# A change to a kernel

A Trainium2 kernel in Tile for eight cores. Each change is traced through the code before it is run; then its result is given, and at the end why.

## The inputs

From the reference program:

~~~python
D_MODEL = 1024
BATCH = 1
SEQ = 512
DEPTH = 2
N_MIXERS = 2
N_HGRN_LAYERS = (DEPTH + 1) // 2
N_ATTN_LAYERS = DEPTH // 2
HGRN_EXPAND = 128
HGRN_HEADS = D_MODEL // HGRN_EXPAND
HGRN_HEAD_K = HGRN_EXPAND
HGRN_HEAD_V = D_MODEL // HGRN_HEADS
HGRN_CHUNK = 32
ATTN_HEAD_DIM = 64
ATTN_HEADS = D_MODEL // (2 * ATTN_HEAD_DIM)
ATTN_BLOCK = 128
ROPE_THETA = 10000.0
MOE_GROUPS = 4
MOE_EXPERTS_PER_GROUP = 8
MOE_EXPERTS = MOE_GROUPS * MOE_EXPERTS_PER_GROUP
MOE_TOP_K = 2
MOE_FF = D_MODEL // 2
MOE_BLOCK = 256
DEEPNORM_ALPHA = (2 * DEPTH) ** 0.25
DEEPNORM_BETA = (8 * DEPTH) ** -0.25
NORM_EPS = 1e-5
kernel_name = "hybrid_hgrn2_diffattn_hmoe_deepnorm"
_drawn_inputs = setup_float32
def setup_float32(seed: int = 0) -> dict:
    key = jax.random.key(0)
    ks = jax.random.split(key, 24)
    D, F, E = D_MODEL, MOE_FF, MOE_EXPERTS
    nrm = lambda k, shape, s: jax.random.normal(k, shape, jnp.float32) * s
    hgrn_w_in = nrm(ks[6], (N_HGRN_LAYERS, D, 4 * D), D ** -0.5)
    hgrn_w_in = hgrn_w_in.at[:, :, 2 * D:3 * D].multiply(DEEPNORM_BETA)
    attn_w_in = nrm(ks[10], (N_ATTN_LAYERS, D, 3 * D), D ** -0.5)
    attn_w_in = attn_w_in.at[:, :, 2 * D:].multiply(DEEPNORM_BETA)
    return {
        "x": nrm(ks[0], (BATCH, SEQ, D), 1.0),
        "c": nrm(ks[1], (BATCH, D), 1.0),
        "ada_w": nrm(ks[2], (DEPTH, D, 6 * D), 0.5 * D ** -0.5),
        "ada_b": nrm(ks[3], (DEPTH, 6 * D), 0.02),
        "ln_g": 1.0 + nrm(ks[4], (DEPTH, 2, D), 0.02),
        "ln_b": nrm(ks[5], (DEPTH, 2, D), 0.02),
        "hgrn_w_in": hgrn_w_in,
        "hgrn_w_out": nrm(ks[7], (N_HGRN_LAYERS, D, D), DEEPNORM_BETA * D ** -0.5),
        "hgrn_lb": nrm(ks[8], (N_HGRN_LAYERS, HGRN_HEADS * HGRN_HEAD_K), 0.5),
        "hgrn_norm_w": 1.0 + nrm(ks[9], (N_HGRN_LAYERS, HGRN_HEAD_V), 0.02),
        "attn_w_in": attn_w_in,
        "attn_w_out": nrm(ks[11], (N_ATTN_LAYERS, D, D), DEEPNORM_BETA * D ** -0.5),
        "attn_lambda": nrm(ks[12], (N_ATTN_LAYERS, 4, ATTN_HEAD_DIM), 0.1),
        "attn_subln_w": 1.0 + nrm(ks[13], (N_ATTN_LAYERS, 2 * ATTN_HEAD_DIM), 0.02),
        "router_g_w": nrm(ks[14], (DEPTH, D, MOE_GROUPS), D ** -0.5),
        "router_g_b": nrm(ks[15], (DEPTH, MOE_GROUPS), 0.01),
        "router_e_w": nrm(ks[16], (DEPTH, D, E), D ** -0.5),
        "router_e_b": nrm(ks[17], (DEPTH, E), 0.01),
        "moe_w1": nrm(ks[18], (DEPTH, E, D, F), D ** -0.5),
        "moe_w3": nrm(ks[19], (DEPTH, E, D, F), D ** -0.5),
        "moe_w2": nrm(ks[20], (DEPTH, E, F, D), DEEPNORM_BETA * F ** -0.5),
    }
def setup_float32(seed=0):
    import zlib
    import numpy as np
    out = dict(_drawn_inputs(seed))
    spreads = {}
    factors = {'ada_b': 4.767,
     'hgrn_norm_w': 146.846,
     'attn_lambda': 8.0,
     'attn_subln_w': 110.116,
     'router_g_b': 198.155,
     'router_e_b': 168.593}
    for name, (base, spread) in spreads.items():
        noise = np.random.default_rng([zlib.crc32(name.encode()), seed]).standard_normal(out[name].shape)
        drawn = base * np.exp(spread * noise) if base else spread * noise
        out[name] = __import__('jax').numpy.asarray(drawn.astype(out[name].dtype))
    for name, factor in factors.items():
        out[name] = (out[name] * factor).astype(out[name].dtype)
    return out
def setup_inputs():
    return {k: jnp.asarray(v).astype(jnp.bfloat16) for k, v in setup_float32(0).items()}
~~~

## The kernel

This version passes the check below. Parts that the changes do not touch are left out, as marked.

~~~python
import math
import numpy as np
import ml_dtypes
from concourse import mybir
import concourse.bass as bass
from concourse.dve_ops import TENSOR_MUL_SAT
from concourse.kernels.custom_comms.mesh import tile_mesh_allgather_device, tile_mesh_alltoall_device
AF = mybir.ActivationFunctionType
ALU = mybir.AluOpType
AX = mybir.AxisListType
BF = mybir.dt.bfloat16
F32 = mybir.dt.float32
# ... lines 13 to 21 left out
def input_shard_spec():
    A = ("core_a", "core_b", "hbm")
    F4 = ("core_a", "core_b")
    return {"c": (None, A), "ada_w": (None, A, None),
            "moe_w1": (None, None, None, F4), "moe_w3": (None, None, None, F4),
            "moe_w2": (None, None, F4, None)}
def _consts():
# ... lines 29 to 36 left out
    add("ident", np.eye(128))
# ... lines 38 to 59 left out
def kernel(tc, ins, outs):
# ... lines 61 to 63 left out
    _body(tc, ins, outs, order)
def _body(tc, ins, outs, order):
    nc = tc.nc
    V, S_, T, GP = nc.vector, nc.scalar, nc.tensor, nc.gpsimd
# ... lines 68 to 73 left out
    with tc.sbuf_pool(name="sb", bufs=1) as sb, tc.sbuf_pool(name="ex", bufs=4) as ex:
        pid = nc.partition_id()
# ... lines 76 to 79 left out
        ident = C("ident")
# ... lines 81 to 97 left out
        awin = sb.tile([128, 8, 3, 128], BF, name="awin")
# ... lines 99 to 110 left out
        def bc(v, n=64):
            return v.unsqueeze(2).to_broadcast([128, 8, n])
        ewt = {}
        eslice = bass.ds
        paced, depth = [], [2]
# ... lines 116 to 118 left out
        V.memset(epsT[:], EPS)
        def pdma(out, in_, probe):
            if len(paced) >= depth[0]:
                j = len(paced) % 64
                nc.sync.dma_start(out=junk[:, j:j + 1], in_=paced[-depth[0]])
            nc.sync.dma_start(out=out, in_=in_)
            paced.append(probe)
        def gate(ap):
            nc.sync.dma_start(out=(junk if ap.dtype == BF else junk32)[0:1, 0:1], in_=ap)
        def bcast_ag(cc, k, out, in_, pat, **kw):
            return cc.remote_dma_broadcast_einops(out, in_, remote_sem=cc.sems[k], repeat=pat, **kw)
        def load_up(i, g):
            h4 = (pid & 1) * 4
            w1 = ex.tile([128, 4, 8, 128], BF, name="w1")
            w3 = ex.tile([128, 4, 8, 128], BF, name="w3")
            w2 = ex.tile([128, 4, 1024], BF, name="w2")
            ewt[i, g] = (w1, w3, w2)
            for a in range(0, 4, 2):
                e = bass.ds(h4 + (g * 8 + a), 2)
                pdma(w1[:, a:a + 2, :, :].rearrange("p e k f -> p e (k f)"), ins["moe_w1"][i, e, :, :].rearrange("e (p k) f -> p e (k f)", p=128), w1[0:1, a, 0, 0:1])
                pdma(w3[:, a:a + 2, :, :].rearrange("p e k f -> p e (k f)"), ins["moe_w3"][i, e, :, :].rearrange("e (p k) f -> p e (k f)", p=128), w3[0:1, a, 0, 0:1])
        def load_down(i, g):
            h4 = (pid & 1) * 4
            w2 = ewt[i, g][2]
            for a in range(0, 4, 2):
                e = bass.ds(h4 + (g * 8 + a), 2)
                pdma(w2[:, a:a + 2, :], ins["moe_w2"][i, e, :, :].rearrange("e f d -> f e d"), w2[0:1, a, 0:1])
        HV = []
        def half(r, dt):
            if dt == 0:
                HV.append((sb.tile([128, 8, 64], BF, name="rbf", tag="rbf"), sb.tile([128, 8, 64], BF, name="sqb", tag="sqb")))
            if dt % 4 == 3:
# ... lines 151 to 154 left out
        def warm(ps, n, tag="warm", bufs=1):
            wp = ps.tile([128, 512], F32, name="warm", tag=tag, bufs=bufs)[:, 0:256]
            for _ in range(n):
                T.matmul(wp, ident, consts[:, 0:256], start=True, stop=True)
        with tc.sbuf_pool(name="hpo", bufs=1) as ho:
# ... lines 160 to 163 left out
            with tc.sbuf_pool(name="ip", bufs=1) as ip:
                c_sb = ip.tile([128, 1], BF, name="c_sb")
                nc.sync.dma_start(out=c_sb[:], in_=ins["c"][0, :].rearrange("(p o) -> p o", o=1))
                nc.scalar.dma_start(out=consts[:, 0:NC0], in_=cdram[:, 0:NC0])
                aw = {}
                def load_aw(i, a):
                    aw[i, a] = ho.tile([128, 2048], BF, name="aw", tag="aw", bufs=3)
                    nc.sync.dma_start(out=aw[i, a][:], in_=ins["ada_w"][i, :, a * 2048:(a + 1) * 2048])
                load_aw(0, 0)
                vecB = ip.tile([96, 128], BF, name="vecB")
                nc.sync.dma_start(out=vecB[:], in_=ins["ada_b"][:, :].rearrange("i (t p) -> (i t) p", p=128))
                x_sb = ex.tile([128, 4, 1024], BF, name="x_sb", tag="w2")
                for q in range(4):
                    nc.sync.dma_start(out=x_sb[:, q, :], in_=ins["x"][0, q * 128:(q + 1) * 128, :])
# ... lines 178 to 185 left out
                V.tensor_tensor(cond[:, 1:2], cf[:], cond[:, 0:1], op=ALU.subtract)
                def modpart(mps, lhs, out):
# ... lines 188 to 192 left out
                    S_.copy(hi[:, :n], p[:, :n, 0])
# ... lines 194 to 199 left out
                warm(ps, 8, "pj", 3)
                modpart(ps, std(0, 0), mA[:])
                tile_mesh_allgather_device(tc, mAall[:], mA[:], "R p f -> S p R f", replica_groups=G)
                for s in (1, 0, 2, 3):
                    if s == 1:
                        gate(mA[0:1, 0:1])
                    nc.sync.dma_start(out=win[:, :, s, :], in_=ins["hgrn_w_in"][0, :, bass.ds(pid * 128 + s * 1024, 128)].rearrange("(k p) f -> p k f", p=128))
                nc.sync.dma_start(out=consts[:, NC0:], in_=cdram[:, NC0:])
                vecA = ip.tile([66, 128], BF, name="vecA")
                nc.sync.dma_start(out=vecA[64:65, :], in_=ins["hgrn_norm_w"][:, :])
                nc.sync.dma_start(out=vecA[65:66, :], in_=ins["attn_subln_w"][:, :])
                nc.sync.dma_start(out=vecA[0:32, :], in_=ins["ln_g"][:, :, :].rearrange("i j (t p) -> (i j t) p", p=128))
                nc.sync.dma_start(out=vecA[32:64, :], in_=ins["ln_b"][:, :, :].rearrange("i j (t p) -> (i j t) p", p=128))
                load_aw(0, 1)
                load_aw(0, 2)
                nc.sync.dma_start(out=slotid[:], in_=sdram[:, :])
                def load_small(i):
                    nc.sync.dma_start(out=vKb[:, i, 0:2, :], in_=ins["ada_b"][i, 3072:5120].rearrange("(c p k) -> p c k", c=2, p=128))
                    nc.sync.dma_start(out=vKb[:, i, 2, :], in_=ins["ln_g"][i, 0, :].rearrange("(p k) -> p k", p=128))
                    nc.sync.dma_start(out=vKb[:, i, 3, :], in_=ins["ln_b"][i, 0, :].rearrange("(p k) -> p k", p=128))
                    nc.sync.dma_start(out=wrb[i][:, :, 0:4], in_=ins["router_g_w"][i, :, :].rearrange("(k p) f -> p k f", p=128))
                    nc.sync.dma_start(out=wrb[i][:, :, 8:40], in_=ins["router_e_w"][i, :, :].rearrange("(k p) f -> p k f", p=128))
                    nc.sync.dma_start(out=rb[i][:, 0:4], in_=ins["router_g_b"][i:i + 1, :].partition_broadcast(64))
                    nc.sync.dma_start(out=rb[i][:, 8:40], in_=ins["router_e_b"][i:i + 1, :].partition_broadcast(64))
                load_small(0)
                load_small(1)
                xp = [ps.tile([128, 2, 512], BF, name="xtp", tag=("xtp", "xtp", "oT", "modp")[a], bufs=(2, 2, 1, 1)[a]) for a in range(4)]
                vB = sb.tile([128, 96], F32, name="vB")
                pv2 = ps.tile([128, 96], BF, name="pv2", tag="pv")
                T.transpose(pv2[:], vecB[:], ident[0:96, 0:96])
                for q in range(4):
                    for dt in range(8):
                        T.transpose(xp[dt // 2][:, dt % 2, q * 128:(q + 1) * 128], x_sb[:, q, dt * 128:(dt + 1) * 128], ident)
                V.tensor_copy(vB[:], pv2[:])
                V.tensor_reduce(mod[:, 0:16], mAall[:].rearrange("p r f -> p f r"), axis=AX.X, op=ALU.add)
                V.tensor_tensor(mod[:, 0:16], mod[:, 0:16], vB[:, 0:16], op=ALU.add)
                V.tensor_scalar(mod[:, 8:16], mod[:, 8:16], 1.0, None, op0=ALU.add)
                for dt in range(8):
                    xv = xp[dt // 2][:, dt % 2, :]
                    if dt in (2, 5, 7):
                        S_.activation(hT[:, dt, :], xv, AF.Identity, bias=mod[:, dt:dt + 1], scale=mod[:, 8 + dt:9 + dt])
# ... lines 241 to 248 left out
                warm(ps, 4, "pj", 3)
# ... lines 250 to 253 left out
                S_.activation(KK[:], zp[:], AF.Sigmoid, scale=-1.0)
                for a in range(4):
                    V.tensor_scalar(xoA[:, 2 * a:2 * a + 2, :], xp[a][:, :, bass.ds(pid * 64, 64)], ALPHA, None, op0=ALU.mult)
                qp = proj(0)
                qb = ho.tile([128, 512], BF, name="qb", tag="qb")
                S_.copy(qb[:], qp[:])
# ... lines 260 to 266 left out
                S_.copy(vb[:], vp[:])
# ... lines 268 to 273 left out
                V.tensor_tensor(ad[:], pd[:], ident.unsqueeze(1).to_broadcast([128, 4, 128]), op=ALU.mult)
                pv = ps.tile([128, 66], BF, name="pv", tag="pv")
                T.transpose(pv[:], vecA[:], ident[0:66, 0:66])
                S_.copy(vA[:], pv[:])
                gp_ = proj(3)
                gs = ho.tile([128, 512], F32, name="gs", tag="gs")
                S_.activation(gs[:], gp_[:], AF.Sigmoid)
                gw = ho.tile([128, 512], F32, name="gw", tag="gw")
                S_.activation(gw[:], gp_[:], AF.Identity, scale=vA[:, 64:65])
# ... lines 283 to 287 left out
                def finish_mod_v(i):
                    if i == 0:
                        V.tensor_reduce(mBs[:, 0:48], mB0all[:].rearrange("p r f -> p f r"), axis=AX.X, op=ALU.add)
                        return
                    V.tensor_reduce(mBs[:, 48:112], mB1l[0][:].rearrange("p r f -> p f r"), axis=AX.X, op=ALU.add)
# ... lines 293 to 318 left out
            def router_prep_p(i):
# ... lines 320 to 323 left out
                GP.tensor_tensor(W[:], wf[:], A[:].unsqueeze(2).to_broadcast([128, 8, 40]), op=ALU.mult)
                Wp.append(W)
                GP.tensor_tensor(wf[:], wf[:], B[:].unsqueeze(2).to_broadcast([128, 8, 40]), op=ALU.mult)
                Ks.append(combine(vK[:, i, 2, :], vK[:, i, 3, :], modK[:, i, 1, :], modK[:, i, 0, :], "k%d" % i))
                wfs[i] = wf
            def router_prep_s(i):
                WS = sb.tile([128, 2, 40], F32, name="WS", tag="WS")
                V.tensor_reduce(WS[:, 0, :], Wp[i][:].rearrange("p k f -> p f k"), axis=AX.X, op=ALU.add)
                V.tensor_reduce(WS[:, 1, :], wfs[i][:].rearrange("p k f -> p f k"), axis=AX.X, op=ALU.add)
# ... lines 333 to 345 left out
            if True:
                wout = {}
                wout[0] = [ex.tile([128, 4, 1024], BF, name="wout0%d" % a, tag=tg) for a, tg in enumerate(("w1", "w3"))]
                for k in range(0, 4, 2):
                    pdma(wout[0][k // 4][:, k % 4:k % 4 + 2, :], ins["hgrn_w_out"][0, k * 128:(k + 2) * 128, :].rearrange("(k p) f -> p k f", p=128), wout[0][k // 4][0:1, k % 4, 0:1])
                for k in range(4, 8, 2):
                    pdma(wout[0][k // 4][:, k % 4:k % 4 + 2, :], ins["hgrn_w_out"][0, k * 128:(k + 2) * 128, :].rearrange("(k p) f -> p k f", p=128), wout[0][k // 4][0:1, k % 4, 0:1])
                nc.sync.dma_start(out=lp[:], in_=ins["attn_lambda"][0:1, :, :].rearrange("o a b -> o (a b)").partition_broadcast(128))
                if True:
# ... lines 355 to 365 left out
                    for li, h in enumerate(LEVELS):
# ... lines 367 to 378 left out
                        for _ in range(3):
                            T.matmul(wfill[:], ident, consts[:, 0:256], start=True, stop=True)
# ... lines 381 to 384 left out
                        fk = FV[:, :, 1].unsqueeze(2)
                        GP.tensor_tensor(K2[:, 0:n3, :], K2[:, 0:n3, :], fk[:, 0:n3, :].to_broadcast([128, n3, h]), op=ALU.mult)
                        V.tensor_tensor(Q2, Q2, FV[:, :, 0].unsqueeze(2).to_broadcast([128, nb, h]), op=ALU.mult)
                        V.tensor_tensor(K2[:, n3:nb, :], K2[:, n3:nb, :], fk[:, n3:nb, :].to_broadcast([128, nb - n3, h]), op=ALU.mult)
# ... lines 389 to 391 left out
                        V.tensor_tensor(al[:], pl[:], C("m%d" % h).unsqueeze(1).to_broadcast([128, 4, 64]), op=ALU.mult)
                        last = (OV, al)
                        if li == 5:
                            hi0 = ho.tile([128, 48], F32, name="hi", tag="hi", bufs=2)
                            S_.copy(hi0[:], mp_[:, :, 0])
                        if li == 6:
                            V.tensor_tensor(mB0[:], hi0[:], mp_[:, :, 1], op=ALU.add)
                            bcast_ag(c0, 0, mB0all[:], mB0[:], "R p f -> S p R f")
# ... lines 400 to 404 left out
                    for _ in range(4):
                        T.matmul(wfill[:], ident, consts[:, 0:256], start=True, stop=True)
                    a1 = ho.tile([128, 2, 128], BF, name="a1", tag="a1")
                    S_.copy(a1[:], p1[:])
# ... lines 409 to 415 left out
                    for _ in range(5):
                        T.matmul(wfill[:], ident, consts[:, 0:256], start=True, stop=True)
                    a2 = ho.tile([128, 2, 256], BF, name="a2", tag="ad")
                    S_.copy(a2[:], p2[:])
# ... lines 420 to 433 left out
                    for _ in range(26):
                        T.matmul(wfill[:], ident, consts[:, 0:256], start=True, stop=True)
                    for hh in range(2):
                        hs = slice(hh * 256, hh * 256 + 256)
                        S_.activation(rs[:, hs], sss[hh][:], AF.Ln, bias=epsT[:], scale=1.0 / 128)
                        S_.activation(rs[:, hs], rs[:, hs], AF.Exp, scale=-0.5)
# ... lines 440 to 442 left out
                r = sb.tile([128, 8, 64], F32, name="r", tag="r")
                def outproj(i, og, wo, xoA, r, nwarm):
                    oall = sb.tile([128, 8, 64], BF, name="oall", tag="oall")
                    with tc.collective(replica_groups=G, shared_outs=[oall[:]], sems=1) as cc:
                        inc = cc.remote_dma_broadcast_einops(oall[:], og[:].rearrange("p (s f) -> p s f", s=8), remote_sem=cc.sems[0], rearrange="R p S f -> S p R f")
                        if i == 0:
                            finish_mod_p(0)
                            router_prep_p(0)
                        cc.wait_inc(cc.sems[0], inc, acquire=[oall[:]])
                    if i == 0:
                        gate(og[0:1, 0:1])
                        load_up(0, 0)
                    with tc.psum_pool(name="psC", bufs=1) as ps:
                        if nwarm:
                            warm(ps, nwarm)
                        for dt in range(8):
                            yp = ps.tile([128, 512], F32, name="yp", tag="yp", bufs=5)
                            for k in range(8):
                                T.matmul(yp[:, 0:64], wo[k // 4][:, k % 4, dt * 128:(dt + 1) * 128], oall[:, k, :], start=(k == 0), stop=(k == 7))
                            V.scalar_tensor_tensor(r[:, dt, :], yp[:, 0:64], M(i, 2)[:, dt:dt + 1], xoA[:, dt, :], op0=ALU.mult, op1=ALU.add)
                            half(r, dt)
                outproj(0, og, wout[0], xoA, r, 0)
                X1 = [combineA(LNG(i, 0), LNB(i, 0), "x1%d" % i) for i in range(2)]
                X2 = combineA(LNG(0, 1), LNB(0, 1), "x2")
        def ln_rows(ps, r, halves, W=None, also=None):
# ... lines 468 to 474 left out
            for k in range(8):
                T.transpose(tr[k // 4][:, k % 4 * 128:k % 4 * 128 + 128], rbf[:, k, :], ident)
# ... lines 477 to 484 left out
            warm(ps, 9)
# ... lines 486 to 489 left out
            V.scalar_tensor_tensor(va, st[:, 37:38], 1.0 / 1024, m2, op0=ALU.mult, op1=ALU.subtract)
            V.tensor_scalar(va, va, 0.0, EPS, op0=ALU.max, op1=ALU.add)
            S_.activation(rs, va, AF.Ln)
            S_.activation(rs, rs, AF.Exp, scale=-0.5)
            V.scalar_tensor_tensor(nm, mu, -1.0, rs, op0=ALU.mult, op1=ALU.mult)
            return tr, st2, mu, rs, nm
        def norm_rows(tr, mu, rs, nm):
            zr = sb.tile([64, 1024], BF, name="zr", tag="zr")
            S_.activation(zr[:, 0:512], tr[0][:], AF.Identity, bias=nm, scale=rs)
            V.tensor_scalar(zr[:, 512:1024], tr[1][:], mu, rs, op0=ALU.subtract, op1=ALU.mult)
            return zr
        def moe(i, r, nwarm):
            rout = sb.tile([128, 8, 64], F32, name="rout", tag="r2")
            with tc.sbuf_pool(name="mp", bufs=1) as mp:
                zall = mp.tile([128, 4, 1024], BF, name="zall", tag="xw", bufs=3)
                wt = sb.tile([64, 16], BF, name="wt", tag="wt")
                wallA = mp.tile([128, 4, 8], BF, name="wallA")
                wallB = mp.tile([128, 4, 8], BF, name="wallB")
                xs = mp.tile([128, 8, 1024], BF, name="xs")
                zk = mp.tile([128, 4, 128], BF, name="zk", tag="t", bufs=2)
                xk = mp.tile([128, 512], BF, name="xk", tag="s", bufs=2)
                kab = mp.tile([128, 2], F32, name="kab")
                zp = mp.tile([64, 8, 128], BF, name="zp", tag="act", bufs=2)
                with tc.collective(replica_groups=G, shared_outs=[wallA[:], zall[:], wallB[:], zk[:], xs[:, :, 0:512]], sems=5) as cc, tc.psum_pool(name="psL", bufs=1) as ps:
# ... lines 514 to 518 left out
                    zr = sb.tile([64, 1024], BF, name="zr", tag="zr")
                    zq = zp[:].rearrange("t k p -> t p k")
                    S_.activation(zq[:, 0:64, :], tr[0][:].rearrange("t (p k) -> t p k", k=8), AF.Identity, bias=nm, scale=rs)
                    L = sb.tile([64, 40], F32, name="L", tag="L")
                    t_ = sb.tile([64, 40], F32, name="t_", tag="t_")
                    V.scalar_tensor_tensor(t_[:], cs[i][:], nm, bb[i][:], op0=ALU.mult, op1=ALU.add)
                    V.scalar_tensor_tensor(L[:], lg[:, 0:40], rs, t_[:], op0=ALU.mult, op1=ALU.add)
                    gx = sb.tile([64, 8], F32, name="gx", tag="gx")
                    gi = sb.tile([64, 8], mybir.dt.uint32, name="gi", tag="gi")
                    V.max(gx[:], L[:, 0:8])
                    V.max_index(gi[:], gx[:], L[:, 0:8])
                    gif = sb.tile([64, 1], F32, name="gif", tag="gif")
                    V.tensor_scalar(gif[:], gi[:, 0:1], 1.0, None, op0=ALU.add)
                    V.tensor_scalar(wt[:, 8:12], iota1[0:64, 0:4], gif[:], None, op0=ALU.is_equal)
                    V.tensor_scalar(wt[:, 12:16], iota1[0:64, 0:4], gif[:], None, op0=ALU.is_gt)
                    ainc = bcast_ag(cc, 0, wallA[:], wt[:, 8:16], "R (q p) f -> S (R p) q f", sizes={"q": 4})
                    V.tensor_scalar(zq[:, 64:128, :], tr[1][:].rearrange("t (p k) -> t p k", k=8), mu, rs, op0=ALU.subtract, op1=ALU.mult)
                    zv = zr[:].rearrange("t (p k) -> t p k", k=8)
                    S_.copy(zv[:, 0:64, :], zq[:, 0:64, :])
                    V.tensor_copy(zv[:, 64:128, :], zq[:, 64:128, :])
                    kinc = cc.remote_dma_broadcast_einops(zk[:], zp[:], remote_sem=cc.sems[3], rearrange="R (q p) S f -> S (R p) q f", sizes={"q": 4})
                    zinc = bcast_ag(cc, 1, zall[:], zr[:], "R (q p) f -> S (R p) q f", sizes={"q": 4})
# ... lines 541 to 560 stand in the diff
                    gTs = mp.tile([128, 1024], BF, name="gTs")
# ... lines 562 to 568 stand in the diff
                        T.matmul(cum[:, 0:4, :], ones, lt[:, q, :].unsqueeze(1).to_broadcast([128, 4, 4]), start=(q == 0), stop=False, skip_group_check=True)
                    for q in range(4):
                        for q2 in range(q):
                            T.matmul(cum[:, q, :], ones, goh[:, q2, :], start=False, stop=False, skip_group_check=True)
                        T.matmul(cum[:, q, :], C("tri"), goh[:, q, :], start=False, stop=True, skip_group_check=True)
                    for a, v in ((4, goh), (5, lt)):
                        for q in range(4):
                            T.matmul(cum[:, a, :], ones, v[:, q, :], start=(q == 0), stop=(q == 3), skip_group_check=True)
                    key = mp.tile([128, 4, 4], F32, name="key")
                    V.scalar_tensor_tensor(key[:], cum[:, 0:4, :], 1.0, goh, op0=ALU.add, op1=ALU.mult)
                    V.tensor_reduce(rank[:], key[:], axis=AX.X, op=ALU.add)
                    for q in range(4):
                        V.tensor_scalar(P[:, q, :], iota1[:], rank[:, q:q + 1], None, op0=ALU.is_equal)
# ... lines 582 to 610 stand in the diff
                    V.reduce_sum(den[:], pw[:], axis=AX.X)
                    V.tensor_tensor(den[:], den[:], gsum[:], op=ALU.mult)
# ... lines 613 to 618 stand in the diff
                S_.preload_act_table_set("silu_and_others")
                S_.activation(gTs[:, 512:1024], ident[:, 0:1].to_broadcast([128, 512]), AF.Identity, scale=0.0)
                ycomp = mp.tile([128, 1024, 8], BF, name="ycomp")
                h4 = (pid & 1) * 4
                wm = mp.tile([128, 4, 32, 4], BF, name="wm", tag="t", bufs=2)
                GP.tensor_copy(wm[:], wallB[:, :, bass.ds(h4, 4)].unsqueeze(2).to_broadcast([128, 4, 32, 4]))
                regs, offr = {}, {}
                psD = tc.psum_pool(name="psD", bufs=1)
# ... lines 627 to 638 left out
                xws, gws = {0: xs[:, :, 0:512]}, {0: gTs[:, 0:512]}
                acts = {}
                def window(g):
                    xws[g] = mp.tile([128, 8, 512], BF, name="xw", tag="xw", bufs=3)
                    for k in range(0, 8, 2):
                        GP.tensor_copy(xws[g][:, k:k + 2, :], xs[:, k:k + 2, bass.ds(offr["G", g], 512)])
                    gw_ = sb.tile([128, 512], BF, name="gw_", tag="rbf") if g == 3 else sb.tile([128, 512], BF, name="gw_", tag="zr") if g == 2 else mp.tile([128, 512], BF, name="gw_", tag="gw_")
                    GP.tensor_copy(gw_[:], gTs[:, bass.ds(offr["G", g], 512)])
                    gws[g] = gw_[:]
                if True:
                    def bank(name):
                        return ps.tile([128, 512], F32, name=name, tag="bank", bufs=4)
                    dn = [ps.tile([128, 512], F32, name="dn%d" % a) for a in range(3)]
                    for a in range(6):
                        T.matmul(dn[a % 3][:], ident, consts[:, 0:512], start=True, stop=True)
                    for k in range(4):
                        load_regs("V", V, k, True)
                        load_regs("S", S_, k, True)
                        load_regs("T", T, k, False)
# ... lines 658 to 667 stand in the diff
                        load_off("G", GP, g)
                    window(1)
                    window(2)
                    def own(k0):
                        if k0 == 0:
                            xss.append(ps.tile([128, 8, 64], F32, name="xsp", tag="xsp"))
                        xsp = xss[0]
                        for k in range(k0, k0 + 4):
                            for q in range(4):
                                T.matmul(xsp[:, k, :], zall[:, q, k * 128:(k + 1) * 128], P[:, q, bass.ds(pid * 64, 64)], start=(q == 0), stop=(q == 3))
# ... lines 678 to 683 stand in the diff
                        if j == 0:
                            acts[g] = mp.tile([128, 4, 512], BF, name="act", tag="act", bufs=2)
                        act, xw, gw_ = acts[g], xws[g], gws[g]
                        h1, h3, gb = bank("h1"), bank("h3"), bank("gb")
                        for h, w in ((h1, w1), (h3, w3)):
                            for k in range(8):
                                T.matmul(h[:].shape_from_register(tr_), w[:, j, k, :], xw[:, k, :].shape_from_register(tr_), start=(k == 0), stop=(k == 7))
                        T.matmul(gb[:].shape_from_register(tr_), ident[:, j:j + 1].to_broadcast([128, 128]), gw_.shape_from_register(tr_), start=True, stop=True)
                        s = mp.tile([128, 512], BF, name="s", tag="s", bufs=2)
                        S_.activation(s[:].shape_from_register(ar), h1[:].shape_from_register(ar), AF.Silu)
                        t = mp.tile([128, 512], BF, name="t", tag="t", bufs=2)
# ... lines 695 to 698 left out
                    def down(g, dts):
                        w2 = ewt[i, g][2]
                        tr_ = regs["T", g]
                        stg = xs[:].rearrange("p k s -> p (k s)")[:, 0:4096].rearrange("p (s k) -> p s k", k=8)
                        for dt in dts:
                            p = dn[dt % 3]
                            for j in range(4):
                                T.matmul(p[:].shape_from_register(tr_), w2[:, j, dt * 128:(dt + 1) * 128], acts[g][:, j, :].shape_from_register(tr_), start=(j == 0), stop=(j == 3))
# ... lines 707 to 709 left out
                                o_, i_ = (stg if g else ycomp[:, 0:512, :])[:, :, dt].shape_from_register(regs[nm + "8", g]), p[:].shape_from_register(regs[nm, g])
                            else:
                                o_, i_ = ycomp[:, bass.ds(offr[nm, g], 512), dt], p[:]
                            d = S_.activation(o_, i_, AF.Identity) if w == 0 else V.tensor_copy(o_, i_)
                            if g < 3:
                                for x in evs[1 - w]:
                                    tc.declare_no_dep(d.ins, x, reason="the engines write other columns")
                                evs[w].append(d.ins)
# ... lines 718 to 727 stand in the diff
                        for q in range(4):
                            for a in range(2):
                                T.matmul(rv[:, :, q, :], rh[:, a, q:q + 1].to_broadcast([128, 128]), ident, start=(a == 0), stop=(a == 1))
                        S_.copy(rr_[:], rp_[:])
                    def back(q):
                        if i == 0:
                            V.tensor_scalar(PT[:, q, :], rr_[:], slotid[:, q:q + 1], None, op0=ALU.is_equal)
                            return
# ... lines 736 to 747 stand in the diff
                        for j in range(4):
                            up(g, j)
                            if g == 3 and j == 3:
                                S_.preload_act_table_set(LNEXP)
                            down(g - 1, (2 * j, 2 * j + 1))
                        if i == 0 and g == 1:
                            aw1 = [ex.tile([128, 2, 2048], BF, name="aw1", tag=tg) for tg in ("w1", "w3")]
                            for a in range(3):
                                pdma(aw1[a // 2][:, a % 2, :], ins["ada_w"][1, :, a * 2048:(a + 1) * 2048], aw1[a // 2][0:1, a % 2, 0:1])
                        if i == 0 and g == 2:
                            load_up(1, 0)
                            depth[0] = 2
                    yrecv = mp.tile([128, 8, 512], BF, name="yrecv", tag="xw", bufs=3)
# ... lines 761 to 767 left out
                    if i == 1:
                        for a, (nm, tg, nb) in enumerate((("gB", "xoA", 2), ("bB", "r", 1))):
                            t = sb.tile([64, 1024], BF, name=nm, tag=tg, bufs=nb)
                            nc.sync.dma_start(out=t[:], in_=ins[("ln_g", "ln_b")[a]][1, 1:2, :].partition_broadcast(64))
                            gb_rows.append(t)
                psD.__exit__(None, None, None)
                yinc = yc.remote_dma_broadcast_einops(yrecv[:], ycomp[:].rearrange("p s k -> p (s k)")[:, 0:4096].rearrange("p (s f) -> p s f", s=8), remote_sem=yc.sems[0], rearrange="R p S f -> S p R f")
                with tc.psum_pool(name="psE", bufs=1) as ps:
                    if i == 0:
# ... lines 777 to 783 left out
                        hi1 = mp.tile([128, 64], F32, name="hi1", tag="gw_")
                        S_.copy(hi1[:], mp_[:, :, 0])
                        V.tensor_tensor(mB1[:], hi1[:], mp_[:, :, 1], op=ALU.add)
                        bcast_ag(yc, 1, mB1l[0][:], mB1[:], "R p f -> S p R f")
# ... lines 788 to 791 left out
                    warm(ps, 16 if i == 0 else 28)
                    yv = yrecv[:].rearrange("p r (f k) -> p r k f", k=8)
                    for dt in range(8):
                        yp = ps.tile([128, 512], F32, name="yp2", tag="yp2", bufs=4)
                        for rr in range(8):
                            T.matmul(yp[:, 0:64], ident, yv[:, rr, dt, :], start=(rr == 0), stop=(rr == 7))
# ... lines 798 to 804 left out
        with tc.sbuf_pool(name="ap", bufs=1) as ap:
            wout1 = ap.tile([128, 8, 1024], BF, name="wout1")
            zall2 = ap.tile([128, 4, 1024], BF, name="zall2")
            with tc.collective(replica_groups=G, shared_outs=[zall2[:]], sems=1) as cc, tc.psum_pool(name="psM", bufs=1) as ps:
                tr, _, mu, rs, nm = ln_rows(ps, r, HV[-1])
                zr = norm_rows(tr, mu, rs, nm)
                finish_mod_v(1)
                H2.append(combine(LNG(0, 1), LNB(0, 1), M(1, 1), M(1, 0), "h2", V))
                zinc = bcast_ag(cc, 0, zall2[:], zr[:], "R (q p) f -> S (R p) q f", sizes={"q": 4})
                cc.wait_inc(cc.sems[0], zinc, acquire=[zall2[:]])
# ... lines 815 to 823 left out
            gate(zall2[0:1, 0, 0:1])
            depth[0] = 3
            for k in range(0, 8, 2):
                pdma(wout1[:, k:k + 2, :], ins["attn_w_out"][0, k * 128:(k + 2) * 128, :].rearrange("(k p) f -> p k f", p=128), wout1[0:1, k, 0:1])
            load_down(1, 0)
            load_up(1, 1)
            load_down(1, 1)
# ... lines 831 to 834 left out
            V.tensor_reduce(lsum[:], lpm[:], axis=AX.X, op=ALU.add)
            lexp = ap.tile([128, 2], F32, name="lexp")
            S_.activation(lexp[:], lsum[:], AF.Exp)
            nlam = ap.tile([128, 1], F32, name="nlam")
            V.tensor_tensor(nlam[:], lexp[:, 1:2], lexp[:, 0:1], op=ALU.subtract)
# ... lines 840 to 845 left out
            with tc.psum_pool(name="psF", bufs=4) as ps:
                HA, HB = H2[0]
                warm(ps, 25, "o", 4)
# ... lines 849 to 852 left out
                for k in range(8):
                    p = sp("ht", BF, [128, 4, 128])
                    for q in range(4):
                        T.transpose(p[:, q, :], zall2[:, q, k * 128:(k + 1) * 128], ident)
# ... lines 857 to 859 left out
                    else:
                        S_.activation(hv, p[:], AF.Identity, bias=HB[:, k:k + 1], scale=HA[:, k:k + 1])
                qkv = ap.tile([128, 4, 384], BF, name="qkv")
                for q in range(4):
                    p = sp("pqkv")
                    for k in range(8):
                        T.matmul(p[:, 0:384], hall[:, k, q * 128:(q + 1) * 128], awin[:, k, :, :].rearrange("p s f -> p (s f)"), start=(k == 0), stop=(k == 7))
                    if q % 2:
                        V.tensor_copy(qkv[:, q, :], p[:, 0:384])
                    else:
                        S_.copy(qkv[:, q, :], p[:, 0:384])
                Pm2 = ap.tile([128, 4, 64], BF, name="Pm2")
                V.tensor_copy(Pm2[:], PT[:, :, bass.ds(pid * 64, 64)])
                tbs, rots = [], []
                def unperm(sl):
# ... lines 875 to 878 left out
                    S_.copy(tb[:], p[:])
# ... lines 880 to 884 left out
                def rope(m):
# ... lines 886 to 888 left out
                    if m:
                        rt = ap.tile([128, 512], BF, name="rt")
                        S_.copy(rt[:], rots[m][:])
# ... lines 892 to 907 left out
                xs = ps.tile([128, 8, 64], F32, name="xs2", tag="o", bufs=4)
                def own2(ks):
                    for k in ks:
                        for q in range(4):
                            T.matmul(xs[:, k, :], zall2[:, q, k * 128:(k + 1) * 128], Pm2[:, q, :], start=(q == 0), stop=(q == 3))
# ... lines 913 to 922 left out
                S_.copy(vb[:, :, 0:128], vp[:].rearrange("p (q f) -> p q f", q=4))
# ... lines 924 to 1034 left out
        with tc.sbuf_pool(name="fp", bufs=1) as fp, tc.psum_pool(name="psG", bufs=1) as ps:
            fall = fp.tile([128, 4, 1024], BF, name="fall")
            cm = tc.collective(replica_groups=G, shared_outs=[fall[:, q, :] for q in range(4)], sems=4)
            cc = cm.__enter__()
            tr, _, mu, rs, nm = ln_rows(ps, r, HV[-1])
            zf = fp.tile([64, 1024], F32, name="zf")
            zr = fp.tile([64, 1024], BF, name="zrf")
# ... lines 1042 to 1049 left out
            for q in range(4):
                cc.wait_inc(cc.sems[q], finc[q], acquire=[fall[:, q, :]])
# ... lines 1052 to 1059 left out
~~~

## The check

Each version is built for the chip and then run in the instruction-level simulator with its race detector on. The run must end, and the outputs must be finite and agree with the reference within bounds. A version can fail by a data race, a semaphore race, a deadlock, NaN or inf, wrong values, a read of memory that it has not written, or a refusal by the build. The simulator fills memory that was never written with NaN and refuses most reads of bytes that still belong to an earlier tile. Tile gives a tile its slot at its first write; tiles of one tag take their slots in the order in which the code first writes them, while other ready work may be reordered; a deadlock over slots is found when the kernel is built. The race detector takes semaphore waits and drains, with what follows from them, as order. Queue order serves between TensorE's matmuls and transposes, except in the row-tile case below; on another engine it does not order a compute instruction's write after an earlier compute instruction's read, whatever the distance. It also counts as data races, when nothing orders them, two engines on one PSUM bank and 32-partition quadrant, reads included; two matmuls from different row tiles of one tiling mode into one bank and quadrant; and two Pool instructions in which different Q7 cores both read or both write the same 16 partitions, the cores being counted from each operand's start partition. A wait on an engine's compute instruction covers its earlier compute instructions. Most reads of SBUF or PSUM bytes last written under another tensor's name are refused, padding included.

## Change 1, to the kernel above

~~~diff
--- before.py
+++ after.py
@@ -541,20 +541,23 @@
                     KA, KB = Ks[i]
                     V.tensor_copy(kab[:, 0:1], KA[:, bass.ds(pid, 1)])
                     V.tensor_copy(kab[:, 1:2], KB[:, bass.ds(pid, 1)])
-                    if True:
-                        gate(zr[0:1, 512:513])
-                    depth[0] = 3
-                    if i == 1:
-                        for g in (2, 3):
-                            load_up(1, g)
-                            load_down(1, g)
-                    else:
-                        load_down(0, 0)
-                        for g in range(1, 4):
-                            load_up(0, g)
-                            load_down(0, g)
-                        for s in range(3):
-                            pdma(awin[:, :, s, :], ins["attn_w_in"][0, :, bass.ds(pid * 128 + s * 1024, 128)].rearrange("(k p) f -> p k f", p=128), awin[0:1, 0, s, 0:1])
+                    goh = wt[:, 8:12]
+                    gn = sb.tile([64, 1], F32, name="gn", tag="gn")
+                    S_.mul(gn[:], gx[:, 0:1], -1.0)
+                    ge = sb.tile([64, 4], F32, name="ge", tag="ge")
+                    gsum = sb.tile([64, 1], F32, name="gsum", tag="gsum")
+                    S_.activation(ge[:], L[:, 0:4], AF.Exp, bias=gn[:], accum_out=gsum[:])
+                    es = sb.tile([64, 4, 8], F32, name="es", tag="es")
+                    V.tensor_tensor(es[:], L[:, 8:40].rearrange("p (g c) -> p g c", g=4), goh.unsqueeze(2).to_broadcast([64, 4, 8]), op=ALU.mult)
+                    el = sb.tile([64, 8], F32, name="el", tag="el")
+                    V.tensor_reduce(el[:], es[:].rearrange("p g c -> p c g"), axis=AX.X, op=ALU.add)
+                    top = sb.tile([64, 8], F32, name="top", tag="top")
+                    V.max(top[:], el[:])
+                    tn = sb.tile([64, 1], F32, name="tn", tag="tn")
+                    V.tensor_scalar(tn[:], top[:, 0:1], -1.0, None, op0=ALU.mult)
+                    pe = sb.tile([64, 8], F32, name="pe", tag="pe")
+                    S_.activation(pe[:], el[:], AF.Exp, bias=tn[:])
+                    S_.activation(xs[:, :, 512:1024], ident[:, 0:1].unsqueeze(2).to_broadcast([128, 8, 512]), AF.Identity, scale=0.0)
                     cc.wait_inc(cc.sems[0], ainc, acquire=[wallA[:]])
                     goh = wallA[:, :, 0:4]
                     lt = wallA[:, :, 4:8]
@@ -562,7 +565,6 @@
                     rank = mp.tile([128, 4], F32, name="rank")
                     P = mp.tile([128, 4, 512], BF, name="P", tag="act", bufs=2)
                     ci = mp.tile([1, 8], I32, name="ci")
-                    S_.activation(xs[:, :, 512:1024], ident[:, 0:1].unsqueeze(2).to_broadcast([128, 8, 512]), AF.Identity, scale=0.0)
                     warm(ps, 11)
                     cum = ps.tile([128, 6, 4], F32, name="cum")
                     for q in range(4):
@@ -582,29 +584,6 @@
                     V.tensor_scalar(ci[:, 0:4], cum[0:1, 4, :], 1.0, None, op0=ALU.max)
                     V.tensor_copy(ci[:, 4:8], cum[0:1, 5, :])
                     cc.wait_inc(cc.sems[3], kinc, acquire=[zk[:]])
-                    warm(ps, 4)
-                    gk = ps.tile([128, 512], F32, name="gk")
-                    for q in range(4):
-                        T.matmul(gk[:], zk[:, q, :], P[:, q, :], start=(q == 0), stop=(q == 3))
-                    V.tensor_scalar(xk[:], gk[:], kab[:, 0:1], kab[:, 1:2], op0=ALU.mult, op1=ALU.add)
-                    xinc = bcast_ag(cc, 4, xs[:, :, 0:512], xk[:], "R p f -> S p R f")
-                    warm(ps, nwarm)
-                    goh = wt[:, 8:12]
-                    gn = sb.tile([64, 1], F32, name="gn", tag="gn")
-                    S_.mul(gn[:], gx[:, 0:1], -1.0)
-                    ge = sb.tile([64, 4], F32, name="ge", tag="ge")
-                    gsum = sb.tile([64, 1], F32, name="gsum", tag="gsum")
-                    S_.activation(ge[:], L[:, 0:4], AF.Exp, bias=gn[:], accum_out=gsum[:])
-                    es = sb.tile([64, 4, 8], F32, name="es", tag="es")
-                    V.tensor_tensor(es[:], L[:, 8:40].rearrange("p (g c) -> p g c", g=4), goh.unsqueeze(2).to_broadcast([64, 4, 8]), op=ALU.mult)
-                    el = sb.tile([64, 8], F32, name="el", tag="el")
-                    V.tensor_reduce(el[:], es[:].rearrange("p g c -> p c g"), axis=AX.X, op=ALU.add)
-                    top = sb.tile([64, 8], F32, name="top", tag="top")
-                    V.max(top[:], el[:])
-                    tn = sb.tile([64, 1], F32, name="tn", tag="tn")
-                    V.tensor_scalar(tn[:], top[:, 0:1], -1.0, None, op0=ALU.mult)
-                    pe = sb.tile([64, 8], F32, name="pe", tag="pe")
-                    S_.activation(pe[:], el[:], AF.Exp, bias=tn[:])
                     pw = sb.tile([64, 8], F32, name="pw", tag="pw")
                     den = sb.tile([64, 1], F32, name="den", tag="den")
                     V.scalar_tensor_tensor(pw[:], el[:], top[:, 1:2], pe[:], op0=ALU.is_ge, op1=ALU.mult)
@@ -613,6 +592,27 @@
                     V.reciprocal(den[:], den[:])
                     V.tensor_scalar(wt[:, 0:8], pw[:], den[:], None, op0=ALU.mult)
                     winc = bcast_ag(cc, 2, wallB[:], wt[:, 0:8], "R (q p) f -> S (R p) q f", sizes={"q": 4})
+                    warm(ps, 4)
+                    gk = ps.tile([128, 512], F32, name="gk")
+                    for q in range(4):
+                        T.matmul(gk[:], zk[:, q, :], P[:, q, :], start=(q == 0), stop=(q == 3))
+                    V.tensor_scalar(xk[:], gk[:], kab[:, 0:1], kab[:, 1:2], op0=ALU.mult, op1=ALU.add)
+                    xinc = bcast_ag(cc, 4, xs[:, :, 0:512], xk[:], "R p f -> S p R f")
+                    if True:
+                        gate(xk[0:1, 0:1])
+                    depth[0] = 3
+                    if i == 1:
+                        for g in (2, 3):
+                            load_up(1, g)
+                            load_down(1, g)
+                    else:
+                        load_down(0, 0)
+                        for g in range(1, 4):
+                            load_up(0, g)
+                            load_down(0, g)
+                        for s in range(3):
+                            pdma(awin[:, :, s, :], ins["attn_w_in"][0, :, bass.ds(pid * 128 + s * 1024, 128)].rearrange("(k p) f -> p k f", p=128), awin[0:1, 0, s, 0:1])
+                    warm(ps, nwarm)
                     cc.wait_inc(cc.sems[2], winc, acquire=[wallB[:]])
                     cc.wait_inc(cc.sems[1], zinc, acquire=[zall[:]])
                     cc.wait_inc(cc.sems[4], xinc, acquire=[xs[:, :, 0:512]])
@@ -658,10 +658,6 @@
                         if k:
                             load_off("V", V, k)
                             load_off("S", S_, k)
-                    gp_ = bank("gp_")
-                    for q in range(4):
-                        T.matmul(gp_[:], wm[:, q].rearrange("p a b -> p (a b)"), P[:, q, :], start=(q == 0), stop=(q == 3))
-                    S_.copy(gTs[:, 0:512], gp_[:])
                     xo = sb.tile([128, 8, 64], F32, name="xo", tag="xoA", bufs=2)
                     XA, XB = X1[i]
                     for g in range(1, 4):
@@ -678,6 +674,16 @@
                         if k0:
                             V.tensor_tensor(xo[:], xsp[:], bc(XA[:]), op=ALU.mult)
                     xss = []
+                    own(0)
+                    own(4)
+                    rh = mp.tile([128, 2, 4], BF, name="rh")
+                    rr_ = sb.tile([128, 512], F32, name="rr_", tag="r")
+                    V.tensor_copy(rh[:, 0, :], rank[:])
+                    V.tensor_tensor(rh[:, 1, :], rank[:], rh[:, 0, :], op=ALU.subtract)
+                    gp_ = bank("gp_")
+                    for q in range(4):
+                        T.matmul(gp_[:], wm[:, q].rearrange("p a b -> p (a b)"), P[:, q, :], start=(q == 0), stop=(q == 3))
+                    S_.copy(gTs[:, 0:512], gp_[:])
                     def up(g, j):
                         w1, w3, _ = ewt[i, g]
                         tr_, vr, ar = regs["T", g], regs["V", g], regs["S", g]
@@ -718,10 +724,6 @@
                             elif dt % 4 == 3:
                                 V.tensor_copy(ycomp[:, bass.ds(offr["V", 3], 512), dt - 3:dt + 1], stg[:, :, dt - 3:dt + 1])
                     evs = [[], []]
-                    rh = mp.tile([128, 2, 4], BF, name="rh")
-                    rr_ = sb.tile([128, 512], F32, name="rr_", tag="r")
-                    V.tensor_copy(rh[:, 0, :], rank[:])
-                    V.tensor_tensor(rh[:, 1, :], rank[:], rh[:, 0, :], op=ALU.subtract)
                     def ranks():
                         rp_ = ps.tile([128, 512], F32, name="rp_", tag="xsp")
                         rv = rp_[:].rearrange("m (r q j) -> m r q j", r=8, q=4)
@@ -736,12 +738,9 @@
                         V.scalar_tensor_tensor(PT[:, q, :], rr_[:], slotid[:, q:q + 1], iota1[:], op0=ALU.is_equal, op1=ALU.mult, accum_out=tkf[:, q:q + 1])
                         if q == 3:
                             V.tensor_scalar(tid[:], tkf[:], -1.0, None, op0=ALU.add)
+                    ranks()
+                    window(3)
                     for j in range(4):
-                        if j < 2:
-                            own(4 * j)
-                        elif j == 2:
-                            ranks()
-                            window(3)
                         up(0, j)
                     GP.tensor_tensor(xo[:], xo[:], bc(XB[:]), op=ALU.add)
                     for g in range(1, 4):
~~~

### Trace

1. Hunks in order.
- Hunk 1 removes `gate(zr[0:1, 512:513])` and the weight loads (`ex` tags w1, w3, w2; `awin`). In their place go the expert softmax front (gn, ge, gsum, es, el, top, tn, pe) and the zeroing of `xs[:, :, 512:1024]`.
- Hunk 2 drops the old zeroing line.
- Hunk 3 removes the gk matmuls, `xk`, `xinc`, a warm and the old softmax front from before pw/den.
- Hunk 4 puts gk, `xk`, `xinc`, `gate(xk[0:1, 0:1])` and the loads after `winc`.
- Hunk 5 removes the `gp_` matmuls and `S_.copy(gTs[:, 0:512], gp_[:])` from before the windows.
- Hunk 6 adds `own(0)`, `own(4)`, rh/rr_, and the `gp_` block after them.
- Hunks 7 and 8 remove the old rh block, and move `ranks()` and `window(3)` ahead of the `up(0, j)` loop.

2. Softmax front. Does the name `goh` reach the wrong user? `es` reads `goh = wt[:, 8:12]`; `goh = wallA[:, :, 0:4]` is bound after pe, and cum and key follow it. Both get the right one. gx, L and wt[:, 8:12] are written before. `wt[:, 0:8]` is written after the ainc broadcast has been traced from columns 8:16, which are other columns. Closed.

3. Zeroing of xs. It writes columns 512:1024, while xinc delivers columns 0:512. Its source `ident` is loaded long before. Disjoint; closed.

4. Gate and loads. Can the sync queue stand for ever on `gate(xk)`? `xk` needs gk, which needs P and the kinc wait; kinc was issued earlier, from zp. None of these needs the moved weights. For i=0, tag w1 gets wout00, then (0,0), (0,1), (0,2), (0,3). The fifth takes the slot of wout00, whose last reader is `outproj`, already traced. `xk` is BF, so the gate goes to `junk`, a matching dtype. `xk` holds one of two "s" slots until xinc and the gate finish. The second `s` of `up` then waits on finished work only. Closed.

5. Semaphores. The waits stay on sems 0, 3, 2, 1, 4, with winc, zinc and xinc bound before their waits. Each sem has one broadcast. Closed.

6. PSUM in psD: four "bank", three dn and one "xsp" make eight banks. `rp_` follows `xsp` in one slot; the last printed reader of xsp is `V.tensor_tensor(xo[:], xsp[:], ...)` under `own(4)`, traced before `ranks()`. Closed.

7. Tag "xw", three slots: zall, xws[1], xws[2], then xws[3] in zall's slot. The readers of zall are the own matmuls, now before `window(3)`. Tag "act": zp, P, act0, act1. P's readers gk, own and gp_ all precede `up(1, 0)`. Tag "t": zk, wm, then t tiles; wm's reader gp_ precedes `up(0, 0)`. No cycle.

8. The moved `gp_` block. Who writes `gTs[:, 0:512]` before its first read? In the new text, the order is: `load_off("G", GP, g)`, `window(1)`, `window(2)`, `def own`, `own(0)`, `own(4)`, rh, then gp_ and `S_.copy(gTs[:, 0:512], gp_[:])`. But `window(g)` runs when called, and contains
`GP.tensor_copy(gw_[:], gTs[:, bass.ds(offr["G", g], 512)])`.
So for g=1 and g=2 the GpSimd read of gTs is traced before the ScalarE write.

9. What does gTs hold then? `gTs` is a fresh mp tile, and the only printed earlier write is `S_.activation(gTs[:, 512:1024], ident..., scale=0.0)`, the right half. The window covers columns off to off+511. If off for group 1 is 128, columns 128..511 are unwritten and 512..639 are zero. With off below 512 in any case, some column of the left half is read. Only off = 512, every token in group 0, would avoid it. Lines 627 to 638 are left out, but the passing order needed no other writer there.

10. Could Tile put the copy first? Dependencies follow the traced order: read then write gives a write-after-read edge, so the ScalarE copy waits for the window's read. Reordering cannot mend it, and there is no race either, since the pair is ordered. `window(3)` comes after the gp_ block and is sound; `gws[0]` is a view read by `up(0, j)` later, also sound. Had the read succeeded, gw_ would carry NaN or old bytes into `gb` for groups 1 and 2.

11. Ranking. The slot, bank and semaphore checks close. The read of `gTs` left of column 512 by `window(1)` in the first MoE occurs on every schedule, before any output. Those bytes are either never written or left under another tensor's name from an earlier pool such as hpo or ip. The forecast is a refused read of unwritten memory, with NaN downstream as the less likely first sign.

Verdict before the run: it reads memory that it has not written, or goes out of bounds (chance of passing: 3 in 100).

### Result

The version read memory that it had not written, or went out of bounds.

~~~text
concourse.bass_interp.WorkerFailure: Worker process crashed during simulation: 2 (exit code 1), 3 (exit code 1), 5 (exit code 1)
Worker 2 raised RuntimeError: Attempt to read data for sbuf tensor gTs_924 (id: 125) accessed memory that's partially uninitialized
(The other workers' errors are in this exception's `raised`, and on stderr.)
~~~

## Trying a fix

Steps 8 and 9 found this fault: gTs_924, reported by worker 2, is the tile that `window(1)` reads left of column 512, and "partially uninitialized" fits its written right half. Calling windows 1 and 2 after the gTs copy keeps the change's own-first order.

~~~diff
--- before.py
+++ after.py
@@ -663,6 +663,4 @@
                     for g in range(1, 4):
                         load_off("G", GP, g)
-                    window(1)
-                    window(2)
                     def own(k0):
                         if k0 == 0:
@@ -685,4 +683,6 @@
                         T.matmul(gp_[:], wm[:, q].rearrange("p a b -> p (a b)"), P[:, q, :], start=(q == 0), stop=(q == 3))
                     S_.copy(gTs[:, 0:512], gp_[:])
+                    window(1)
+                    window(2)
                     def up(g, j):
                         w1, w3, _ = ewt[i, g]
~~~

Both halves of gTs are now written before any window reads them. The xw order stays zall, window 1, window 2, window 3, and zall's own matmuls precede all three windows. The xs columns are still read before `stg` reuses them, and `up(1, 0)` comes later. No tile or PSUM bank is added. The remaining risk is a second fault that the early crash hid among the moved softmax and weight loads. Chance of passing: 88 in 100.

The patched version passed the check.

The run confirms that once both windows follow the gTs copy, the read of unwritten columns is gone and no second fault shows in the simulator; the patched version was not run on a chip. It cures the fault and keeps own(0) and own(4) first. What it gives up is placing the Pool copies of windows 1 and 2 ahead of those matmuls. Calling them just before `ranks()`, below the local functions, would serve too.

## Why change 1 failed

The rule comes from the check's statement: bytes must be written before they are read. Dependencies follow traced order, so a copy written below its reader can only wait for it. In the passing kernel the `gp_` block and its ScalarE copy stood above both window calls, which protected their reads. By the code a chip would be harmed too (not run): `gw_` would take old SBUF bytes as gates.

The trace in hindsight. Steps 8 and 9 decided it, and step 10 rightly excluded a rescue by reordering.

One step has a miscount. Step 1 says hunk 3 removes "a warm"; it removes two, `warm(ps, 4)` and `warm(ps, nwarm)`, and hunk 4 adds both back. Nothing rested on it.

Step 9's offsets rest on left-out lines: the body of `load_off` is not printed, and 128 was an example. The failing run settles that some offset reached unwritten columns and that no hidden writer covered them. It stopped before it could test all of the slot, bank and semaphore checks of steps 4 to 7; the patched version passed with them in place.

To carry over. When a write into a tile is moved down past calls of local functions, open each function body and check whether it reads that tile; here the read sat inside `window`, outside the moved lines.
